# A change to a kernel

A Trainium2 kernel in raw Bass. Each change is traced through the code before it is run; then its result is given, and at the end why.

## The inputs

From the reference program:

~~~python
D_MODEL = 1024
BATCH = 1
SEQ = 1024
DEPTH = 2
GRID_W = 64
CTX_LEN = 256
ATT_HEADS = 8
ATT_KV_HEADS = 2
ATT_HEAD_DIM = 64
ATT_WIDTH = ATT_HEADS * ATT_HEAD_DIM
KV_WIDTH = ATT_KV_HEADS * ATT_HEAD_DIM
WINDOW = 128
BLOCK = 128
ROPE_BASE = 10000.0
M_HEADS = 4
M_HEAD_DIM = 128
M_WIDTH = M_HEADS * M_HEAD_DIM
CONV_K = 5
CHUNK = 128
N_DIR = 2
MIX_WIDTH = ATT_WIDTH + M_WIDTH
EPS = 1e-6
SPLIT_SIZES = (ATT_WIDTH, KV_WIDTH, KV_WIDTH, ATT_WIDTH, M_WIDTH, M_WIDTH, M_WIDTH, M_WIDTH, M_WIDTH, N_DIR * M_HEADS, N_DIR * M_HEADS)
IN_COLS = 2 * ATT_WIDTH + 2 * KV_WIDTH + 5 * M_WIDTH + 2 * N_DIR * M_HEADS
DEPTH_2 = 1
MIX_WIDTH_2 = D_MODEL
N_MIXERS = 4
GROUP_WIDTH = MIX_WIDTH_2 // N_MIXERS
ATT_HEADS_2 = 4
ATT_VDIM = GROUP_WIDTH // ATT_HEADS_2
ATT_QK = ATT_VDIM // 2
Q_BLOCK = 128
CONV_WIDTH = 31
CONV_GROUPS = 4
FNET_GROUPS = 4
SGU_CHUNK = 128
SGU_GROUPS = 4
D_FF = 4 * D_MODEL
A_COLS = 3 * GROUP_WIDTH
B_COLS = 2 * GROUP_WIDTH
C_COLS = GROUP_WIDTH
def setup_inputs(seed=0):
    out = dict(first_inputs(seed))
    for name, value in second_inputs(seed + 1).items():
        if name != "x":
            out[name + "_2"] = value
    return out
def setup_inputs(seed=0):
    import zlib
    import numpy as np
    out = dict(_drawn_inputs(seed))
    spreads = {}
    factors = {'norm_g': 4.315, 'conv_b': 24.695, 'sink': 8.0, 'head_g': 5.747}
    for name, (base, spread) in spreads.items():
        noise = np.random.default_rng([zlib.crc32(name.encode()), seed]).standard_normal(out[name].shape)
        drawn = base * np.exp(spread * noise) if base else spread * noise
        out[name] = __import__('jax').numpy.asarray(drawn.astype(out[name].dtype))
    for name, factor in factors.items():
        out[name] = (out[name] * factor).astype(out[name].dtype)
    return out
~~~

## The kernel

This version passes the check below. Parts that the changes do not touch are left out, as marked.

~~~python
from contextlib import ExitStack
import numpy as np
import concourse.bass as bass
from concourse import mybir
F32 = mybir.dt.float32
BF16 = mybir.dt.bfloat16
F16 = mybir.dt.float16
F32R = mybir.dt.float32r
ACT = mybir.ActivationFunctionType
ALU = mybir.AluOpType
AX_X = mybir.AxisListType.X
P = 128
D_MODEL = 1024
KT = D_MODEL // P
SEQ, CTX = 1024, 256
NX, NC = SEQ // P, CTX // P
NTOK = SEQ + CTX
NTILE = NX + NC
DEPTH = 2
HEADS, KV, DH = 8, 2, 64
MH, MD = 4, 128
MW = MH * MD
# ... lines 23 to 38 left out
SMALL = 3264
# ... lines 40 to 42 left out
        self.sem, self.base, self.n = sem, 0, 0
# ... lines 44 to 49 left out
def host_constants():
# ... lines 51 to 99 left out
    high, low = np.repeat([1, 1, 0, 0], 32), np.repeat([0, 0, 1, 1], 32)
    rows, four = np.arange(P)[:, None, None], np.arange(4)[None, :, None]
# ... lines 102 to 104 left out
    high, low = np.repeat([1, 0, 1, 0], 32), np.repeat([0, 1, 0, 1], 32)
    out["rep"] = np.concatenate([rep_q, np.stack([copy * high, copy * low], 1).astype(f)[:, None]], 1)
    return out
def pairs(eng, n, body):
    for t in range(2):
        body(t, t)
    with eng.Fori(1, n) as i:
        for u in range(2):
            body(2 * i + u, u)
def host_layout(inputs):
    f = np.float32
    def rows(w):
        return w.reshape(w.shape[0] // P, P, w.shape[1]).transpose(1, 0, 2)
# ... lines 118 to 120 left out
    def spread(v):
        return np.broadcast_to(v[None], (P,) + v.shape)
    i = {k: np.asarray(v) for k, v in inputs.items()}
    o = dict(host_constants())
# ... lines 125 to 132 stand in the diff
    for d in range(2):
# ... lines 134 to 138 left out
    cut = np.cumsum((HEADS * DH, KV * DH, KV * DH, HEADS * DH, MW, MW, MW, MW, MW, 2 * MH, 2 * MH))
    w_tm, w_ft = [[] for _ in TM_WIDTH], []
    for w in i["w_in"]:
        aq, ak, av, az, mq, mk, mv, mo, mz, mi, mf, _ = np.split(w, cut, 1)
# ... lines 143 to 145 left out
        w_ft.append(np.stack([rows(m) for m in [ak] + q + sum([np.split(m, 4, 1) for m in (az, mq, mk)], [])]))
# ... lines 147 to 168 left out
        at = DH * (g % 2)
# ... lines 170 to 175 left out
def build(nc, A, out):
    with ExitStack() as ctx:
        def sb(name, shape, dt=F32):
            return ctx.enter_context(nc.sbuf_tensor(f"{name}_sb", shape, dt))
        ident = sb("ident", [P, P])
        rot = sb("rot", [P, P])
        small = sb("small", [P, SMALL])
# ... lines 183 to 186 left out
        scc = sb("scc", [P, KT, 2])
        mod = sb("mod", [P, 2, 2 * KT])
        norm_g = sb("norm_g", [P, DEPTH, KT])
        mod_scale = sb("mod_scale", [P, 2, KT])
        pick = small[:, 1024 + 3 * NTILE * 36:][:, 0:2 * P].rearrange("p (v m) -> p v m", v=2)
        gate_rows = small[:, 0:D_MODEL]
# ... lines 193 to 211 left out
        ARENA = 47700
        arena = sb("arena", [P, ARENA])
        arena_at = nc.sbuf_base - 4 * ARENA
        XH, XL, V_TM, TW, TS = 0, 10240, 20480, 22016, 38400
        QT, KR, CST, ROWS, TRIG, ROPE, ACC = 26112, 31232, 33920, 36504, 39064, 41112, 42904
# ... lines 217 to 222 left out
        def part(at, *shape):
            n = int(np.prod(shape))
            assert at + n <= ARENA, (at, shape)
            return shaped(arena[:, at:at + n], shape)
# ... lines 227 to 230 left out
        def apart(name, at, *shape):
            n = int(np.prod(shape))
            assert at + n <= ARENA, (at, shape)
            return shaped(nc.alloc_sbuf_tensor_at(f"{name}_sb", [P, n], F32, offset=arena_at + 4 * at)[:, :], shape)
# ... lines 235 to 250 stand in the diff
        q_t = part(QT, 4, NTILE, P)
# ... lines 252 to 290 left out
        gate, gate_c, final_g = part(ACC, D_MODEL), part(ACC + 1024, D_MODEL), part(ACC + 1024, D_MODEL)
        sq_junk = part(ROWS, D_MODEL)
        sq_last = part(ROWS + 1024, D_MODEL)
        ps = ctx.enter_context(nc.psum_tensor("ps", [P, 8, 512], F32))
# ... lines 295 to 376 left out
        x_dram = [A["xall"]] + [dram(f"x_{l + 1}", [NTILE, P, D_MODEL]) for l in range(DEPTH)]
        def layer_tiles(l):
            return NTILE if l < DEPTH - 1 else NX
        def first_block_layer(l, block, sems):
            def sem(name):
                sems.append(nc.alloc_semaphore(name=f"{name}_{l}"))
                return sems[-1]
# ... lines 384 to 387 left out
            const_ld = sem("const_ld")
            CONSTS = [(ident[:, :], "ident"), (rot[:, :], "rot"), (sel[:, :, :], "sel"), (tri[:, :, :], "tri"),
                      (cc[:, :, :], "cc"), (pick[64:66, :, :], "pick"), (norm_g[:, :, :], "norm_g"),
                      (conv_w[:, :, :, :], "conv_w"), (conv_b[:, :, :], "conv_b"), (gate_b[:, :, :], "gate_b"),
# ... lines 392 to 405 stand in the diff
            pads = sem_per_layer("pads")
# ... lines 407 to 432 left out
            p_w, p_fg = sem_per_layer("p_w"), sem_per_layer("p_fg")
# ... lines 434 to 440 stand in the diff
                    body(b, b, WIN, WIN)
                with eng.Fori(1, NX // 2 - 1) as i:
# ... lines 443 to 448 left out
            def tm_products():
                made = []
# ... lines 451 to 454 left out
            def tm_evacuated(i):
                of = tm_products()
# ... lines 457 to 459 left out
            def mlstm_steps(step, ctx_outputs):
                for j in range(NTILE):
                    tiles = (NX + j, NTILE - 1 - j) if j < NC else (j - NC, NX - 1 - (j - NC))
                    after = None if j == NTILE - 1 else NX + j + 1 if j < NC - 1 else j + 1 - NC
                    step(j, tiles, ctx_outputs or j >= NC, after, ctx_outputs or j >= NC - 1)
            @block.sync
            def _(sp):
# ... lines 467 to 484 stand in the diff
                    def store(i, b, t):
                        evacuated, n = tm_evacuated(i)
                        to, width = targets[b](t)
                        sp.wait_ge(evacuated, n)
# ... lines 489 to 500 stand in the diff
                                sp.dma_start(ft_raw[n % 2], A["w_ft"][l, n - 1]).then_inc(ft_w[l][n % 2], 16)
                        if i >= 3:
                            store(i - 3, *made[i - 3])
                    for i in range(TM_ALL - 3, TM_ALL):
                        store(i, *made[i])
                def ft(l):
                    sp.wait_ge(nt_tr, NTILE)
                    sp.dma_start(cos_t, A["cos"]).then_inc(ft_trig[l], 16)
                    sp.dma_start(sin_t, A["sin"]).then_inc(ft_trig[l], 16)
# ... lines 510 to 531 left out
                def mlstm(l):
# ... lines 533 to 537 left out
                    def step(j, tiles, outputs, next_tile, next_outputs):
# ... lines 539 to 544 left out
                        if j == 1:
                            sp.wait_ge(a_out[l], nt)
                            sp.dma_start(w_out, A["w_out"][l]).then_inc(p_w[l], 16)
                    mlstm_steps(step, nt > NX)
                def output(l):
                    nt = layer_tiles(l)
                    if l == DEPTH - 1:
                        sp.dma_start(final_g, A["final_g"]).then_inc(p_fg[l], 16)
                    sp.wait_ge(m_h[l], 2 * nt)
                    sp.wait_ge(m_del[l], 2 * NTILE)
                    sp.wait_ge(m_w[l], 2 * nt)
# ... lines 556 to 562 stand in the diff
                        sp.dma_start(x_dram[l + 1][t], x_new[u]).then_inc(p_store[l][u], 16)
                    def next_loads(t, u):
                        sp.wait_ge(p_hz[l], t + 1)
# ... lines 566 to 584 stand in the diff
                norm_tm(l)
                ft(l)
                attention(l)
                mlstm(l)
# ... lines 589 to 610 stand in the diff
                                           start=True, stop=True)
                    mm.then_inc(gt_mm, 1)
                def norm_tm(l):
                    def turn(t):
                        u = t % 2
                        pe.wait_ge(nt_xs, t + 1)
                        if t >= 2:
                            pe.wait_ge(nt_ev_act, t - 1)
                            pe.wait_ge(nt_ev_dve, t - 1)
                        for k in range(KT):
                            mm = pe.transpose(ps[:, 2 * u + k // 4, (k % 4) * P:(k % 4 + 1) * P],
                                              xt[t % 3][:, k * P:(k + 1) * P], ident[:, :])
# ... lines 623 to 629 stand in the diff
                            pe.wait_ge(*tm_evacuated(i - 4))
                        for k in range(KT):
                            at, hi, lo = ps[:, 4 + i % 4, 0:TM_WIDTH[b]], xn_hi[:, k, t, :], xn_lo[:, k, t, :]
                            pe.matmul(at, hi, tm_hi[b][:, k, :], start=k == 0, stop=False)
# ... lines 634 to 648 stand in the diff
                        pe.wait_ge(*tm_evacuated(i))
                    pe.wait_ge(nt_ev_act, NTILE)
                    pe.wait_ge(nt_ev_dve, NTILE)
# ... lines 652 to 655 left out
                    def tile(n, ntok):
# ... lines 657 to 660 left out
                        for c, at in enumerate(range(0, ntok, 512)):
                            size = min(512, ntok - at)
                            for k in range(KT):
                                to, hi, lo = ps[:, 3 * u + c, 0:size], ft_hi[u][:, k, :], ft_lo[u][:, k, :]
# ... lines 665 to 836 left out
                def output(l):
                    nt = layer_tiles(l)
                    def turn(t, u):
                        pe.wait_ge(p_hz[l], t + 1)
                        if not isinstance(t, int) or t >= 2:
                            pe.wait_ge(p_ev[l], t - 1)
                        for j in range(MH):
                            mm = pe.transpose(ps[:, 4 + u, j * P:(j + 1) * P], h_z[u][:, j * P:(j + 1) * P], ident[:, :])
                        mm.then_inc(p_tr[l], 1)
# ... lines 846 to 856 left out
                    def product(t, u):
                        pe.wait_ge(p_ev[l], t + 1)
                        pe.wait_ge(p_att[l], t - 1)
                        pe.wait_ge(p_gated[l], t - 1)
                        for c in range(2):
                            for k in range(KT):
# ... lines 863 to 868 stand in the diff
                    pe.wait_ge(m_h[l], 2 * nt)
                    pe.wait_ge(m_c[l], 2 * NTILE)
                    turn(0, 0)
                    turn(1, 1)
# ... lines 873 to 888 stand in the diff
# ... lines 889 to 892 left out
            def _(dve):
                def bcast(col, n):
                    return col.unsqueeze(2).to_broadcast([col.shape[0], col.shape[1], n])
                def setup():
# ... lines 897 to 899 left out
# ... lines 900 to 905 stand in the diff
                    dve.tensor_scalar(stat[:, 1, c:c + 1], stat[:, 0, c:c + 1], 1.0 / D_MODEL, EPS, ALU.mult, ALU.add).then_inc(nt_ms, 1)
                    dve.wait_ge(nt_rs, t + 1)
                    dve.tensor_scalar(xt[t % 3], xt[t % 3], stat[:, 2, c:c + 1], None, ALU.mult).then_inc(nt_xs, 1)
# ... lines 909 to 931 stand in the diff
                    dve.wait_ge(gt_mm, 1)
                    dve.wait_ge(mqk_out[0], 16 * MH)
                    for v in range(n_v):
# ... lines 935 to 952 stand in the diff
                            dve.wait_ge(tm_out[i % 4], 16 * (i // 4))
                        got = ps[:, 4 + i % 4, :]
                        if b == 1:
                            ins = dve.tensor_copy(tm_st[i % 4], got)
                        else:
                            dve.tensor_copy(tm_st[i % 4][:, 0:MD], got[:, 0:MD])
# ... lines 959 to 982 stand in the diff
# ... lines 983 to 987 left out
                def low_ft(n):
                    u = n % 2
                    dve.wait_ge(ft_w_hi, n)
                    dve.tensor_tensor(ft_lo[u], ft_raw[u], ft_hi[u].bitcast(F32), ALU.subtract).then_inc(ft_w_lo, 1)
# ... lines 992 to 1147 left out
                    def rows(g):
                        return slice(g * DH, (g + 1) * DH)
# ... lines 1150 to 1240 left out
                def output(l):
                    nt = layer_tiles(l)
                    def heads_norm(t, u):
# ... lines 1244 to 1253 left out
                    def residual(t, u, gate):
# ... lines 1255 to 1262 left out
                        dve.tensor_tensor(x_new[u], gated, x_in[u], ALU.add).then_inc(p_new[l], 1)
                        if l == DEPTH - 1:
                            dve.wait_ge(f_sq, t + 1)
                            dve.tensor_scalar(stat[:, 1, 4:5], stat[:, 0, 4:5], 1.0 / D_MODEL, EPS, ALU.mult, ALU.add).then_inc(f_ms, 1)
                            dve.wait_ge(f_rs, t + 1)
                            dve.scalar_tensor_tensor(out=x_new[u], in0=x_new[u], scalar=stat[:, 2, 4:5], in1=final_g,
                                                     op0=ALU.mult, op1=ALU.mult).then_inc(f_x, 1)
                    if l == DEPTH - 1:
# ... lines 1271 to 1287 stand in the diff
                mlstm(l)
                output(l)
            @block.scalar
            def _(act):
                def modulation():
                    if l == 0:
                        act.wait_ge(const_ld, CONST_ALL)
                        act.activation(scc[:, :, :], cc[:, :, :], ACT.Silu).then_inc(silu_c, 1)
                def high_tm(b):
                    act.wait_ge(tm_w[b], 16)
                    act.activation(tm_hi[b], tm_raw[b], ACT.Copy).then_inc(tm_w_hi, 1)
                def high_ft(n):
                    u = n % 2
                    act.wait_ge(ft_w[l][u], 16 * ((n + 1) // 2))
                    act.activation(ft_hi[u], ft_raw[u], ACT.Copy).then_inc(ft_w_hi, 1)
                def norm_tm(l):
                    def squares(t):
                        act.wait_ge(nt_ld[t % 3], 16 * (t // 3) + 16)
# ... lines 1306 to 1324 stand in the diff
                            act.wait_ge(tm_out[i % 4], 16 * (i // 4))
                        if b == 0:
                            ins = act.activation(tm_st[i % 4], ps[:, 4 + i % 4, :], ACT.Silu)
# ... lines 1328 to 1348 stand in the diff
                            evacuate(i, b)
# ... lines 1350 to 1631 left out
            def sem(name):
                sems.append(nc.alloc_semaphore(name=f"{name}_{number}"))
                return sems[-1]
# ... lines 1635 to 1666 left out
            xn_hi, xn_lo = sem("xn_hi"), sem("xn_lo")
# ... lines 1668 to 1684 left out
                def load_x(t, u):
                    if not isinstance(t, int) or t >= 2:
                        sp.wait_ge(x_ld[u], 8 * (t - u) if not isinstance(t, int) else 16 * (t // 2))
                    sp.dma_start(x_res[:, t, :], x_dram[DEPTH][t]).then_inc(x_ld[u], 16)
# ... lines 1689 to 1715 left out
                def next_loads(g, u):
                    sp.wait_ge(up_mm, FT * g)
                    load_up(g + 1, 1 - u)
                    sp.wait_ge(dn_mm, 16 * g)
                    load_down(g)
# ... lines 1721 to 1736 left out
                def store(t, u):
                    sp.wait_ge(out_ready, t + 1)
                    sp.dma_start(out[t], out_s[u]).then_inc(out_st[u], 16)
# ... lines 1740 to 2019 left out
                def scale_rows(n, xs, t, u):
                    s = norm_sems[n]
                    mean_square(n, t)
                    dve.wait_ge(s["rs"], t + 1)
                    if not isinstance(t, int) or t >= 2:
                        dve.wait_ge(s["tr"], t - 1)
                    dve.tensor_scalar(xs[u], x_res[:, t, :], stat[:, 2, bass.ds(t, 1)], None, ALU.mult).then_inc(s["xs"], 1)
# ... lines 2027 to 2134 left out
                    def residual(t, u):
                        dve.wait_ge(wo_mm, t + 1)
                        dve.tensor_tensor(x_res[:, t, :], x_res[:, t, :], ps_flat[:, 2048 + 1024 * u:3072 + 1024 * u], ALU.add).then_inc(x_add, 1)
# ... lines 2138 to 2225 left out
                def high(t):
                    s = norm_sems["2"]
                    act.wait_ge(s["ev_act"], t + 1)
                    act.wait_ge(s["ev_dve"], t + 1)
                    for n in range(2):
                        ins = act.activation(xn2_hi[n][:, :, bass.ts(t, P)], xn2_raw[:, 4 * n:4 * n + 4, bass.ts(t, P)], ACT.Copy)
                    ins.then_inc(xn_hi, 1)
# ... lines 2233 to 2296 left out
                    def evacuate(s, h):
                        act.wait_ge(d_t, s + 1)
                        act.activation(w_t[h % 2].rearrange("p n q -> p (n q)"), ps_flat[:, 2048:3072], ACT.Copy).then_inc(d_t_act, 1)
# ... lines 2300 to 2427 left out
                    def low(t):
                        pool.wait_ge(xn_hi, t + 1)
                        for n in range(2):
                            cols = bass.ts(t, P)
                            ins = pool.tensor_tensor(xn2_lo[n][:, :, cols], xn2_raw[:, 4 * n:4 * n + 4, cols], xn2_hi[n][:, :, cols].bitcast(F32),
                                                     ALU.subtract)
                        ins.then_inc(xn_lo, 1)
# ... lines 2435 to 2493 left out
~~~

## The check

Each version is built for the chip and then run in the instruction-level simulator with its race detector on. The run must end, and the outputs must be finite and agree with the reference within bounds. A version can fail by a data race, a semaphore race, a deadlock, NaN or inf, wrong values, a read of memory that it has not written, or a refusal by the build. The simulator fills memory that was never written with NaN and refuses most reads of bytes that still belong to an earlier tile.

## Change 1, to the kernel above

~~~diff
--- before.py
+++ after.py
@@ -125,8 +125,12 @@
     o["wmask"] = (o["wmask"].view(np.uint32) >> 16).astype(np.uint16)
     o["xall"] = np.concatenate([i["x"][0], i["ctx"][0]], 0).reshape(NTILE, P, D_MODEL)
     o["cc"] = np.stack([cols(i["c"][0]), cols(i["c_ctx"])], 2)
-    o["w_ada"] = np.stack([np.stack([rows(w[:, 512 * b:512 * b + 512]) for b in range(6)]) for w in i["w_ada"]])
-    o["b_ada"] = np.broadcast_to(i["b_ada"][None], (2,) + i["b_ada"].shape)
+    o["w_ada"] = i["w_ada"].reshape(DEPTH, KT, P, 3 * D_MODEL)
+    b_ada = np.zeros((DEPTH, P, 2, 512), f)
+    for n in range(6):
+        for v in range(2):
+            b_ada[:, 32 * (n % 4) + v, n // 4] = i["b_ada"][:, 512 * n:512 * (n + 1)]
+    o["b_ada"] = b_ada
     o["norm_g"], o["conv_b"], o["head_g"] = cols(i["norm_g"]), cols(i["conv_b"]), cols(i["head_g"])
     o["conv_w"] = cols(i["conv_w"]).transpose(0, 1, 3, 2)
     gate = np.zeros((36, DEPTH, 2), f)
@@ -235,16 +239,19 @@
         xn_hi, xn_lo = rounded("xn1_hi", XH, KT, NTILE, P), rounded("xn1_lo", XL, KT, NTILE, P)
         xn_hi_flat, xn_lo_flat = [x.rearrange("p k t n -> p k (t n)") for x in (xn_hi, xn_lo)]
         v_tm = part(V_TM, NTILE + 2, P)
-        ada_w = [part(XH + 4096 * u, KT, 512) for u in range(2)]
-        ada_b, mod_rows = arena[0:2, XL:XL + 3 * D_MODEL], arena[0:2, XL + 3 * D_MODEL:XL + 5 * D_MODEL]
+        ada_first = ([part(XL + 2048 * u, 2 * D_MODEL) for u in range(4)], [part(TW + at, D_MODEL) for at in (3072, 7168)],
+                     small[:, 1024:2048].rearrange("p (n m) -> p n m", n=2), part(XL + 9216, 512))
+        ada_late = [part(ROWS + 2048 + 2048 * u, 2 * D_MODEL) for u in range(2)]
+        ada_next = (ada_late, [w[:, 0:D_MODEL] for w in ada_late], part(ACC + 2048, 2, 512), part(ACC + 3072, 512))
         tm_raw = [part(TW + 8192 * (b % 2), KT, n) for b, n in enumerate(TM_WIDTH)]
         tm_lo = [rounded(f"tm_lo{b}", TW + 8192 * (b % 2), KT, n) for b, n in enumerate(TM_WIDTH)]
         tm_hi = [rounded(f"tm_hi{b}", TW + 8192 * (b % 2) + 4096, KT, n) for b, n in enumerate(TM_WIDTH)]
         xt = [part(TS + 1024 * u, D_MODEL) for u in range(3)]
-        xf = [apart(f"xf{u}", TS + 3072 + 1024 * u, KT, P) for u in range(2)]
+        xm = [apart(f"xm{u}", TS + 3072 + 2048 * u, KT, 2 * P) for u in range(2)]
+        x_hat = part(XH, KT, NTILE, P)
         gates_tm = part(TS + 3072, NTILE, 4, 32)
-        junk = part(TS + 5120, D_MODEL)
-        tm_st = [part(TS + 6144 + 512 * u, MW) for u in range(4)]
+        junk = part(V_TM, D_MODEL)
+        tm_st = [part(TS + 7168 + 512 * u, MW) for u in range(4)]
         ft_raw = [part(TW + 2048 * u, KT, P) for u in range(2)]
         ft_lo = [rounded(f"ft_lo{u}", TW + 2048 * u, KT, P) for u in range(2)]
         ft_hi = [rounded(f"ft_hi{u}", TW + 2048 * u + 1024, KT, P) for u in range(2)]
@@ -392,14 +399,17 @@
                       (head_g[:, :, :], "head_g"), (sink[:, :, :], "sink")]
             CONST_ALL = 16 * len(CONSTS)
             setup_dve = sem("setup_dve")
-            ada_ld, ada_use = [sem(f"ada_ld{u}") for u in range(2)], sem("ada_use")
-            silu_c, ada_b_ld, ada_row = sem("silu_c"), sem("ada_b_ld"), sem("ada_row")
-            mod_tr, mod_col, ada_done = sem("mod_tr"), sem("mod_col"), sem("ada_done")
+            silu_c = sem("silu_c")
+            def ada_sems(when, bufs):
+                made = {n: sem(f"ada_{n}_{when}") for n in ("use", "b_ld", "row", "tr", "mod")}
+                return {**made, "ld": [sem(f"ada_ld{u}_{when}") for u in range(bufs)]}
+            ada_own = ada_sems("own", 4) if l == 0 else None
+            ada_after = ada_sems("after", 2) if l < DEPTH - 1 else None
             gt_mm, gt_ev = sem("gt_mm"), sem("gt_ev")
             tm_w, tm_w_hi, tm_w_lo = [sem(f"tm_w{b}") for b in range(4)], sem("tm_w_hi"), sem("tm_w_lo")
             nt_ld = [sem(f"nt_ld{u}") for u in range(3)]
             nt_sq, nt_ms, nt_rs, nt_xs, nt_tr = [sem(n) for n in ("nt_sq", "nt_ms", "nt_rs", "nt_xs", "nt_tr")]
-            nt_ev_act, nt_ev_dve, nt_hi, nt_lo = [sem(n) for n in ("nt_ev_act", "nt_ev_dve", "nt_hi", "nt_lo")]
+            nt_ev_act, nt_ev_dve, nt_mod, nt_hi, nt_lo = [sem(n) for n in ("nt_ev_act", "nt_ev_dve", "nt_mod", "nt_hi", "nt_lo")]
             tm_mm, tm_ev_act, tm_ev_dve = sem("tm_mm"), sem("tm_ev_act"), sem("tm_ev_dve")
             tm_out = [sem(f"tm_out{u}") for u in range(4)]
             gt_zero = sem("gt_zero")
@@ -434,7 +444,7 @@
             p_x, p_o, p_z, p_store = [sem_per_slot(n) for n in ("p_x", "p_o", "p_z", "p_store")]
             p_sig, p_sum, p_hg, p_sq, p_ms, p_rs, p_hn, p_hz, p_tr, p_ev, p_att, p_mm, p_gated, p_new = [sem_per_layer(n) for n in (
                 "p_sig", "p_sum", "p_hg", "p_sq", "p_ms", "p_rs", "p_hn", "p_hz", "p_tr", "p_ev", "p_att", "p_mm", "p_gated", "p_new")]
-            f_sq, f_ms, f_rs, f_x = sem("f_sq"), sem("f_ms"), sem("f_rs"), sem("f_x")
+            f_sq, f_ms, f_rs, f_x = [sem(n) for n in ("f_sq", "f_ms", "f_rs", "f_x")] if l == DEPTH - 1 else 4 * [None]
             def query_blocks(eng, body):
                 nt = layer_tiles(l)
                 for b in range(2):
@@ -467,18 +477,36 @@
                 if l == 0:
                     for view, name in CONSTS:
                         sp.dma_start(view, A[name]).then_inc(const_ld, 16)
+                def load_main(of, s, bufs, k):
+                    n = len(bufs)
+                    if k >= n:
+                        sp.wait_ge(s["use"], k - n + 1)
+                    sp.dma_start(bufs[k % n], A["w_ada"][of, k][:, 0:2 * D_MODEL]).then_inc(s["ld"][k % n], 16)
+                def load_gate(of, s, bufs, k):
+                    sp.wait_ge(s["use"], KT + max(0, k - 1))
+                    sp.dma_start(bufs[k % 2], A["w_ada"][of, k][:, 2 * D_MODEL:]).then_inc(s["ld"][k % 2], 16)
+                def load_x(t):
+                    if t >= 3:
+                        sp.wait_ge(nt_tr, t - 2)
+                    sp.dma_start(xt[t % 3], x_dram[l][t]).then_inc(nt_ld[t % 3], 16)
                 def modulation():
-                    sp.dma_start(ada_b, A["b_ada"][:, l, :]).then_inc(ada_b_ld, 16)
-                    for n in range(6):
-                        if n >= 2:
-                            sp.wait_ge(ada_use, n - 1)
-                        sp.dma_start(ada_w[n % 2], A["w_ada"][l, n]).then_inc(ada_ld[n % 2], 16)
-                        if n == 1:
-                            for u in range(3):
-                                sp.dma_start(xt[u], x_dram[l][u]).then_inc(nt_ld[u], 16)
-                            sp.dma_start(tm_raw[0], A["w_tm0"][l]).then_inc(tm_w[0], 16)
+                    for t in range(3):
+                        load_x(t)
+                    if l == 0:
+                        sp.dma_start(ada_first[2], A["b_ada"][l]).then_inc(ada_own["b_ld"], 16)
+                        for k in range(4):
+                            load_main(l, ada_own, ada_first[0], k)
+                    sp.dma_start(tm_raw[0], A["w_tm0"][l]).then_inc(tm_w[0], 16)
+                    if l == 0:
+                        for k in range(4, KT):
+                            load_main(l, ada_own, ada_first[0], k)
+                            load_x(k - 1)
                 def norm_tm(l):
+                    if l == 0:
+                        load_x(7)
                     sp.dma_start(tm_raw[1], A["w_tm1"][l]).then_inc(tm_w[1], 16)
+                    for t in range(8 if l == 0 else 3, NTILE):
+                        load_x(t)
                     targets = (lambda t: (z_dram[l][t], MW), lambda t: (o_dram[l][t], MW),
                                lambda t: (mv_dram[l][t, :, 0:3, :].rearrange("p h d -> p (h d)"), 3 * MD),
                                lambda t: (mv_dram[l][t, :, 3, :], MD))
@@ -489,12 +517,11 @@
                         sp.dma_start(to, tm_st[i % 4][:, 0:width]).then_inc(tm_out[i % 4], 16)
                     made = tm_products()
                     for i, (b, t) in enumerate(made):
-                        if b == 0 and t + 3 < NTILE:
-                            sp.wait_ge(nt_tr, t + 1)
-                            sp.dma_start(xt[t % 3], x_dram[l][t + 3]).then_inc(nt_ld[t % 3], 16)
                         if t == 0 and b in (1, 2):
                             sp.wait_ge(tm_mm, i)
                             sp.dma_start(tm_raw[b + 1], A[f"w_tm{b + 1}"][l]).then_inc(tm_w[b + 1], 16)
+                        if l == 0 and b == 1 and t < KT:
+                            load_gate(l, ada_own, ada_first[1], t)
                         if t == 0 and b == 3:
                             sp.wait_ge(tm_mm, i)
                             for n in (1, 2):
@@ -556,7 +583,7 @@
                     def load(t, u):
                         sp.dma_start(o_in[u], o_dram[l][t]).then_inc(p_o[l][u], 16)
                         sp.dma_start(z_in[u], z_dram[l][t]).then_inc(p_z[l][u], 16)
-                    def load_x(t, u):
+                    def load_in(t, u):
                         sp.dma_start(x_in[u], x_dram[l][t]).then_inc(p_x[l][u], 16)
                     def store(t, u):
                         sp.wait_ge(p_new[l], t + 1) if l == 0 else sp.wait_ge(f_x, t + 1)
@@ -566,19 +593,32 @@
                         load(t + 2, u)
                     for t in range(2):
                         load(t, t)
-                        load_x(t, t)
+                        load_in(t, t)
+                    if l < DEPTH - 1:
+                        sp.dma_start(ada_next[2], A["b_ada"][l + 1]).then_inc(ada_after["b_ld"], 16)
+                        for k in range(2):
+                            load_main(l + 1, ada_after, ada_next[0], k)
                     next_loads(0, 0)
-                    with sp.Fori(0, NX // 2 - 2) as i:
-                        for u in range(2):
-                            next_loads(2 * i + u + 1, 1 - u)
-                            store(2 * i + u, u)
-                            load_x(2 * i + u + 2, u)
+                    for t in range(NX - 4):
+                        next_loads(t + 1, 1 - t % 2)
+                        if l < DEPTH - 1:
+                            if t < 3:
+                                load_main(l + 1, ada_after, ada_next[0], 2 * t + 2)
+                                load_main(l + 1, ada_after, ada_next[0], 2 * t + 3)
+                            else:
+                                for k in range(2):
+                                    load_gate(l + 1, ada_after, ada_next[1], k)
+                        store(t, t % 2)
+                        load_in(t + 2, t % 2)
                     for t in range(NX - 4, nt):
+                        if l < DEPTH - 1 and t < NX - 1:
+                            for k in (2 * (t - 3), 2 * (t - 3) + 1):
+                                load_gate(l + 1, ada_after, ada_next[1], k)
                         if t + 3 < nt:
                             next_loads(t + 1, (t + 1) % 2)
                         store(t, t % 2)
                         if t + 2 < nt:
-                            load_x(t + 2, t % 2)
+                            load_in(t + 2, t % 2)
                     for u in range(2):
                         sp.wait_ge(p_store[l][u], 16 * (nt // 2))
                 modulation()
@@ -589,22 +629,28 @@
                 output(l)
             @block.tensor
             def _(pe):
-                def modulation():
-                    if l == 0:
-                        pe.wait_ge(silu_c, 1)
-                        pe.wait_ge(const_ld, CONST_ALL)
-                    for n in range(6):
-                        pe.wait_ge(ada_ld[n % 2], 16 * (n // 2 + 1))
-                        for k in range(KT):
-                            mm = pe.matmul(ps[0:2, n, :], scc[:, k, :], ada_w[n % 2][:, k, :], start=k == 0, stop=k == KT - 1)
-                        mm.then_inc(ada_use, 1)
-                    pe.wait_ge(ada_row, 4)
-                    for f in range(2 * KT):
-                        mm = pe.transpose(ps[:, 6, 2 * f:2 * f + 2], mod_rows[:, f * P:(f + 1) * P], ident[0:2, 0:2])
-                    mm.then_inc(mod_tr, 1)
+                def ada_main(s, bufs, k, bank):
+                    n = len(bufs)
+                    pe.wait_ge(s["ld"][k % n], 16 * (k // n) + 16)
+                    for j in range(4):
+                        mm = pe.matmul(ps[32 * j:32 * j + 2, bank, :], scc[:, k, :], bufs[k % n][:, 512 * j:512 * (j + 1)],
+                                       start=k == 0, stop=k == KT - 1)
+                    mm.then_inc(s["use"], 1)
+                def ada_gate(s, bufs, k, bank):
+                    pe.wait_ge(s["ld"][k % 2], 16 * (KT // len(s["ld"])) + 16 * (k // 2) + 16)
+                    for j in range(2):
+                        mm = pe.matmul(ps[32 * j:32 * j + 2, bank, :], scc[:, k, :], bufs[k % 2][:, 512 * j:512 * (j + 1)],
+                                       start=k == 0, stop=k == KT - 1)
+                    mm.then_inc(s["use"], 1)
+                def ada_turn(s, rows, bank):
+                    pe.wait_ge(s["row"], 5)
+                    for f in range(4):
+                        mm = pe.transpose(ps[:, bank, f * P:(f + 1) * P], rows[:, f * P:(f + 1) * P], ident[:, :])
+                    mm.then_inc(s["tr"], 1)
                 def spread_gates(l):
                     pe.wait_ge(ft_ev[l], F_TILES)
-                    pe.wait_ge(ada_row, 6)
+                    if l == 0:
+                        pe.wait_ge(ada_own["row"], 7)
                     for v in range(2 if l < DEPTH - 1 else 1):
                         for n in range(2):
                             mm = pe.matmul(ps[:, 4 + 2 * v + n, :], pick[64:66, v, :], gate_rows[64:66, 512 * n:512 * (n + 1)],
@@ -623,7 +669,7 @@
                         mm.then_inc(nt_tr, 1)
                     def product(i, b, t):
                         if b == 0:
-                            pe.wait_ge(nt_lo, t + 1)
+                            pe.wait_ge(nt_lo, t // 2 + 1)
                         if t == 0:
                             pe.wait_ge(tm_w_lo, b + 1)
                         if i >= 4:
@@ -634,15 +680,32 @@
                             pe.matmul(at, hi, tm_lo[b][:, k, :], start=False, stop=False)
                             mm = pe.matmul(at, lo, tm_hi[b][:, k, :], start=False, stop=k == KT - 1)
                         mm.then_inc(tm_mm, 1)
-                    pe.wait_ge(ada_done, 1)
-                    turn(0)
-                    turn(1)
+                    if l == 0:
+                        pe.wait_ge(const_ld, CONST_ALL)
+                        turn(0)
+                        turn(1)
+                        pe.wait_ge(silu_c, 1)
+                        ada_main(ada_own, ada_first[0], 0, 6)
+                        turn(2)
+                        for k in range(1, 5):
+                            ada_main(ada_own, ada_first[0], k, 6)
+                        for k in range(5, KT):
+                            turn(k - 2)
+                            ada_main(ada_own, ada_first[0], k, 6)
+                        ada_turn(ada_own, ada_first[3], 7)
+                        turned_x = 6
+                    else:
+                        for t in range(3):
+                            turn(t)
+                        turned_x = 3
                     for i, (b, t) in enumerate(tm_products()):
-                        if b == 0 and t + 2 < NTILE:
-                            turn(t + 2)
+                        if b == 0 and t + turned_x < NTILE:
+                            turn(t + turned_x)
                         if b == 1 and t == 0:
-                            pe.wait_ge(nt_lo, NTILE)
+                            pe.wait_ge(nt_lo, NTILE // 2)
                         product(i, b, t)
+                        if l == 0 and b == 1 and 1 <= t <= KT:
+                            ada_gate(ada_own, ada_first[1], t - 1, 0)
                 def ft(l):
                     nt = layer_tiles(l)
                     for i in range(TM_ALL - 4, TM_ALL):
@@ -863,6 +926,16 @@
                                 mm = pe.matmul(ps[:, 2 * u + c, :], mix_st[u][:, k, :], w_out[:, k, 512 * c:512 * (c + 1)],
                                                start=k == 0, stop=k == KT - 1)
                         mm.then_inc(p_mm[l], 1)
+                    def modulation(t):
+                        if l < DEPTH - 1:
+                            if t < 4:
+                                for k in (2 * t, 2 * t + 1):
+                                    ada_main(ada_after, ada_next[0], k, 6)
+                            elif t < 8:
+                                if t == 4:
+                                    ada_turn(ada_after, ada_next[3], 7)
+                                for k in (2 * t - 8, 2 * t - 7):
+                                    ada_gate(ada_after, ada_next[1], k, 6)
                     pe.wait_ge(p_w[l], 16)
                     for t in range(2):
                         first_half(t, t)
@@ -873,16 +946,12 @@
                     second_half(0, 0)
                     second_half(1, 1)
                     turn(2, 0)
-                    last = NX // 2 if nt > NX else NX // 2 - 1
-                    with pe.Fori(1, last) as i:
-                        turn(2 * i + 1, 1)
-                        product(2 * i, 0)
-                        turn(2 * i + 2, 0)
-                        product(2 * i + 1, 1)
-                    turn(nt - 1, 1)
-                    product(nt - 2, 0)
-                    product(nt - 1, 1)
-                modulation()
+                    modulation(0)
+                    for t in range(2, nt):
+                        if t + 1 < nt:
+                            turn(t + 1, (t + 1) % 2)
+                        product(t, t % 2)
+                        modulation(t - 1)
                 norm_tm(l)
                 ft(l)
                 spread_gates(l)
@@ -900,6 +969,29 @@
                     dve.wait_ge(const_ld, CONST_ALL)
                     dve.tensor_copy(ident_bf[:, :], ident[:, :]).then_inc(setup_dve, 1)
                     dve.tensor_scalar(neg_sink[:, :, :], sink[:, :, :], -1.0, None, ALU.mult).then_inc(setup_dve, 1)
+                def rows_of(s, of, rows, bias, bank):
+                    dve.memset(rows, 0.0).then_inc(s["row"], 1)
+                    dve.wait_ge(s["row"], 1)
+                    dve.wait_ge(s["b_ld"], 16)
+                    dve.wait_ge(s["use"], KT)
+                    for j in range(4):
+                        at = slice(32 * j, 32 * j + 2)
+                        dve.tensor_tensor(rows[at, :], ps[at, bank, :], bias[at, 0, :], ALU.add).then_inc(s["row"], 1)
+                def columns_of(s, of, bank):
+                    dve.wait_ge(s["tr"], 1)
+                    if of == 0:
+                        dve.wait_ge(const_ld, CONST_ALL)
+                    got = ps[:, bank, :].rearrange("p (f j v) -> p v j f", f=4, j=4)
+                    dve.tensor_copy(mod[:, :, :].rearrange("p v (j f) -> p v j f", j=4), got[:, 0:2]).then_inc(s["mod"], 1)
+                    dve.wait_ge(s["mod"], 1)
+                    dve.scalar_tensor_tensor(out=mod_scale[:, :, :], in0=mod[:, :, KT:2 * KT], scalar=1.0,
+                                             in1=norm_g[:, of, :].unsqueeze(1).to_broadcast([P, 2, KT]), op0=ALU.add, op1=ALU.mult).then_inc(s["mod"], 1)
+                def gate_rows_of(s, bias, bank):
+                    dve.wait_ge(s["use"], 2 * KT)
+                    for j in range(2):
+                        at = slice(32 * j, 32 * j + 2)
+                        dve.tensor_tensor(gate_rows[64:66, 512 * j:512 * (j + 1)], ps[at, bank, :], bias[at, 1, :], ALU.add)\
+                            .then_inc(s["row"], 1)
                 def scale_rows(t):
                     c = t % 8
                     dve.wait_ge(nt_sq, t + 1)
@@ -909,23 +1001,6 @@
                 def low_tm(b):
                     dve.wait_ge(tm_w_hi, b + 1)
                     dve.tensor_tensor(tm_lo[b], tm_raw[b], tm_hi[b].bitcast(F32), ALU.subtract).then_inc(tm_w_lo, 1)
-                def modulation():
-                    for t in range(3):
-                        scale_rows(t)
-                    low_tm(0)
-                    dve.wait_ge(ada_b_ld, 16)
-                    for n in range(6):
-                        dve.wait_ge(ada_use, n + 1)
-                        to = mod_rows[:, 512 * n:512 * (n + 1)] if n < 4 else gate_rows[64:66, 512 * (n - 4):512 * (n - 3)]
-                        dve.tensor_tensor(to, ps[0:2, n, :], ada_b[:, 512 * n:512 * (n + 1)], ALU.add).then_inc(ada_row, 1)
-                    dve.wait_ge(mod_tr, 1)
-                    if l == 0:
-                        dve.wait_ge(const_ld, CONST_ALL)
-                    got = ps[:, 6, 0:4 * KT].rearrange("p (k v) -> p v k", v=2)
-                    dve.tensor_copy(mod[:, :, :], got).then_inc(mod_col, 1)
-                    dve.wait_ge(mod_col, 1)
-                    dve.scalar_tensor_tensor(out=mod_scale[:, :, :], in0=mod[:, :, KT:2 * KT], scalar=1.0,
-                                             in1=norm_g[:, l, :].unsqueeze(1).to_broadcast([P, 2, KT]), op0=ALU.add, op1=ALU.mult).then_inc(ada_done, 1)
                 def spread_gates(l):
                     n_v = 2 if l < DEPTH - 1 else 1
                     dve.wait_ge(ft_mm[l], F_TILES)
@@ -935,18 +1010,23 @@
                         ins = dve.tensor_copy((gate, gate_c)[v], ps_flat[:, 2048 + 1024 * v:3072 + 1024 * v])
                     ins.then_inc(gt_ev, 1)
                 def norm_tm(l):
-                    def modulate(t):
-                        u, v = t % 2, int(t >= NX)
+                    def keep(t):
                         dve.wait_ge(nt_tr, t + 1)
-                        if t >= 2:
-                            dve.wait_ge(nt_lo, t - 1)
-                        for k in range(4, KT):
-                            ins = dve.tensor_scalar(xf[u][:, k, :], ps[:, 2 * u + 1, (k - 4) * P:(k - 3) * P],
+                        dve.tensor_copy(x_hat[:, 4:8, t, :], ps[:, 2 * (t % 2) + 1, :].rearrange("p (k n) -> p k n", k=4)).then_inc(nt_ev_dve, 1)
+                    def modulate(p):
+                        v = int(2 * p >= NX)
+                        dve.wait_ge(nt_ev_act, 2 * p + 2)
+                        dve.wait_ge(nt_ev_dve, 2 * p + 2)
+                        if p >= 2:
+                            dve.wait_ge(nt_lo, p - 1)
+                        for k in range(KT):
+                            ins = dve.tensor_scalar(xm[p % 2][:, k, :].rearrange("p (t n) -> p t n", t=2), x_hat[:, k, 2 * p:2 * p + 2, :],
                                                     mod_scale[:, v, k:k + 1], mod[:, v, k:k + 1], ALU.mult, ALU.add)
-                        ins.then_inc(nt_ev_dve, 1)
-                    def low(t):
-                        dve.wait_ge(nt_hi, t + 1)
-                        dve.tensor_tensor(xn_lo[:, :, t, :], xf[t % 2], xn_hi[:, :, t, :].bitcast(F32), ALU.subtract).then_inc(nt_lo, 1)
+                        ins.then_inc(nt_mod, 1)
+                    def low(p):
+                        dve.wait_ge(nt_hi, p + 1)
+                        dve.tensor_tensor(xn_lo[:, :, 2 * p:2 * p + 2, :].rearrange("p k t n -> p k (t n)"), xm[p % 2],
+                                          xn_hi[:, :, 2 * p:2 * p + 2, :].rearrange("p k t n -> p k (t n)").bitcast(F32), ALU.subtract).then_inc(nt_lo, 1)
                     def evacuate(i, b, t):
                         dve.wait_ge(tm_mm, i + 1)
                         if i >= 4:
@@ -959,24 +1039,60 @@
                             dve.tensor_copy(v_tm[:, t + 1 if t < NX else t + 2, :], got[:, MD:MD + P])
                             ins = dve.tensor_copy(gates_tm[:, t, :, 0:MH], got[:, MD + P:MD + P + 4 * MH].rearrange("p (n h) -> p n h", n=4))
                         ins.then_inc(tm_ev_dve, 1)
+                    if l == 0:
+                        for t in range(3):
+                            scale_rows(t)
+                        for t in range(3):
+                            keep(t)
+                        for t in range(3, 6):
+                            scale_rows(t)
+                            keep(t)
+                        low_tm(0)
+                        rows_of(ada_own, 0, ada_first[3], ada_first[2], 6)
+                        columns_of(ada_own, 0, 7)
+                        dve.wait_ge(ada_own["mod"], 2)
+                        modulate(0)
+                        scale_rows(6)
+                        low(0)
+                        keep(6)
+                        scale_rows(7)
+                        modulate(1)
+                        low(1)
+                        for t in range(7, NTILE):
+                            keep(t)
+                            if t + 1 < NTILE:
+                                scale_rows(t + 1)
+                            if t < 9:
+                                modulate(t - 5)
+                                low(t - 5)
+                        modulate(4)
+                        low(4)
+                        low_tm(1)
+                    else:
+                        scale_rows(0)
+                        scale_rows(1)
+                        for t in range(NTILE):
+                            if t + 2 < NTILE:
+                                scale_rows(t + 2)
+                            keep(t)
+                            if t == 0:
+                                low_tm(0)
+                            if t % 2:
+                                modulate(t // 2)
+                                low(t // 2)
+                            if t == 6:
+                                low_tm(1)
+                    dve.wait_ge(nt_lo, NTILE // 2)
                     dve.memset(v_tm[:, 0, :], 0.0)
                     dve.memset(v_tm[:, NX + 1, :], 0.0).then_inc(pads[l], 1)
-                    modulate(0)
-                    for t in range(NTILE):
-                        if t + 1 < NTILE:
-                            modulate(t + 1)
-                        low(t)
-                        if t + 3 < NTILE:
-                            scale_rows(t + 3)
-                        if t == 5:
-                            low_tm(1)
-                    dve.wait_ge(nt_lo, NTILE)
                     dve.memset(gates_tm, 0.0).then_inc(gt_zero, 1)
                     for i, (b, t) in enumerate(tm_products()):
                         if b == 1:
                             evacuate(i, b, t)
                             if t == 4:
                                 low_tm(2)
+                            if l == 0 and t == 9:
+                                gate_rows_of(ada_own, ada_first[2], 0)
                         if b == 2 and t == 4:
                             low_tm(3)
                         if b == 3:
@@ -1271,17 +1387,18 @@
                         dve.wait_ge(p_fg[l], 16)
                     for t in range(3):
                         heads_norm(t, t % 2)
-                    def tile(t, u):
-                        heads_norm(t + 3, 1 - u)
-                        residual(t, u, gate)
-                    pairs(dve, NX // 2 - 2, tile)
-                    for t in range(NX - 4, nt):
+                    for t in range(nt):
                         if t + 3 < nt:
                             heads_norm(t + 3, (t + 3) % 2)
+                        if l < DEPTH - 1 and t == 4:
+                            rows_of(ada_after, l + 1, ada_next[3], ada_next[2], 6)
+                        if l < DEPTH - 1 and t == 5:
+                            columns_of(ada_after, l + 1, 7)
                         residual(t, t % 2, gate if t < NX else gate_c)
+                    if l < DEPTH - 1:
+                        gate_rows_of(ada_after, ada_next[2], 6)
                 if l == 0:
                     setup()
-                modulation()
                 norm_tm(l)
                 ft(l)
                 attention(l)
@@ -1306,19 +1423,12 @@
                         if t > 0:
                             act.wait_ge(nt_sq, t)
                         act.activation(junk, xt[t % 3], ACT.Square, accum_out=stat[:, 0, t % 8:t % 8 + 1]).then_inc(nt_sq, 1)
-                    def modulate(t):
-                        u, v = t % 2, int(t >= NX)
+                    def keep(t):
                         act.wait_ge(nt_tr, t + 1)
-                        if t >= 2:
-                            act.wait_ge(nt_lo, t - 1)
-                        for k in range(4):
-                            ins = act.activation(xf[u][:, k, :], ps[:, 2 * u, k * P:(k + 1) * P], ACT.Identity,
-                                                 bias=mod[:, v, k:k + 1], scale=mod_scale[:, v, k:k + 1])
-                        ins.then_inc(nt_ev_act, 1)
-                    def high(t):
-                        act.wait_ge(nt_ev_act, t + 1)
-                        act.wait_ge(nt_ev_dve, t + 1)
-                        act.activation(xn_hi[:, :, t, :], xf[t % 2], ACT.Copy).then_inc(nt_hi, 1)
+                        act.activation(x_hat[:, 0:4, t, :], ps[:, 2 * (t % 2), :].rearrange("p (k n) -> p k n", k=4), ACT.Copy).then_inc(nt_ev_act, 1)
+                    def high(p):
+                        act.wait_ge(nt_mod, p + 1)
+                        act.activation(xn_hi[:, :, 2 * p:2 * p + 2, :].rearrange("p k t n -> p k (t n)"), xm[p % 2], ACT.Copy).then_inc(nt_hi, 1)
                     def evacuate(i, b):
                         act.wait_ge(tm_mm, i + 1)
                         if i >= 4:
@@ -1328,21 +1438,46 @@
                         else:
                             ins = act.activation(tm_st[i % 4][:, 0:3 * MD], ps[:, 4 + i % 4, 0:3 * MD], ACT.Copy)
                         ins.then_inc(tm_ev_act, 1)
+                    nt = layer_tiles(l)
                     for t in range(3):
                         squares(t)
-                    high_tm(0)
-                    act.wait_ge(ada_done, 1)
-                    nt = layer_tiles(l)
-                    for t in range(NTILE + 2):
-                        if t < NTILE:
-                            modulate(t)
-                            high(t)
+                    if l == 0:
+                        for t in range(3):
+                            keep(t)
+                        for t in range(3, 6):
+                            squares(t)
+                            keep(t)
+                        high_tm(0)
+                        for t in range(6, 9):
+                            squares(t)
+                        high(0)
+                        keep(6)
+                        squares(9)
+                        high(1)
+                        for t in range(7, NTILE):
+                            keep(t)
+                            evacuate(t - 7, 0)
+                            if t < 9:
+                                high(t - 5)
+                        high(4)
+                        high_tm(1)
+                        for t in range(3, nt):
+                            evacuate(t, 0)
+                    else:
+                        for t in range(NTILE):
+                            keep(t)
                             if t + 3 < NTILE:
                                 squares(t + 3)
-                            if t == 4:
+                            if t == 0:
+                                high_tm(0)
+                            if t % 2:
+                                high(t // 2)
+                            if t == 5:
                                 high_tm(1)
-                        if 2 <= t < nt + 2:
-                            evacuate(t - 2, 0)
+                            if t >= 4:
+                                evacuate(t - 4, 0)
+                        for t in range(NTILE - 4, nt):
+                            evacuate(t, 0)
                     high_tm(2)
                     for i, (b, t) in enumerate(tm_products()):
                         if b == 2:
~~~

### Trace

1. Hunks in order, no judgement.
 - Host layout: `w_ada` becomes [DEPTH, KT, P, 3072]. `b_ada` becomes [DEPTH, P, 2, 512], with rows at partition 32·(n%4)+v.
 - Arena: `ada_first` puts main buffers at XL, rows at XL+9216, gate buffers at TW+3072 and TW+7168, and bias in `small[:,1024:2048]`. `ada_next` uses ROWS+2048, ACC+2048 and ACC+3072. `xm`, `x_hat`, `junk` and `tm_st` are new or moved.
 - Semaphores: `ada_own` has 4 load semaphores and `ada_after` has 2. `nt_mod` is new.
 - SP: `load_main`, `load_gate` and `load_x` are new, and the output loop is unrolled with layer-1 loads in it.
 - PE: `ada_main`, `ada_gate` and `ada_turn` use banks 6, 7 and 0. `output` gains `modulation(t)`.
 - DVE: `rows_of`, `columns_of` and `gate_rows_of` are new; norm works in pairs; the output loop is unrolled.
 - ACT: `keep`, `high(p)` and a new norm order.

2. Layout values. Row block j, fold f and column p of `rows` hold weight column 512j+128f+p. The transpose puts them at bank column 128f+32j+v, and `"p (f j v) -> p v j f"` maps this to mod index 4j+f. The bias rows use n%4=j, n//4=0 for the first 2048 columns and n=4,5 for the gate. The values agree.

3. Arena spans. Main buffers cover 10240..18432 and rows 19456..19968, both inside `xn_lo`. The first `low(0)` follows `wait_ge(s["use"], KT)` and `wait_ge(s["tr"], 1)`, so both are dead by then. `tm_st` ends at 38400+7168+2048=47616, under 47700. `xm` covers 41472..45568 and meets `tm_st` exactly at its start. `gates_tm` lies over `xm`, and its memset follows `dve.wait_ge(nt_lo, NTILE // 2)`, which implies the last `high`.

4. `x_hat` shares bytes with `xn_hi`. Can `high(p)` overwrite columns not yet modulated? It writes only tiles 2p and 2p+1 after `act.wait_ge(nt_mod, p + 1)`, and modulate p read exactly those tiles. `xm[p%2]` is rewritten after `nt_lo >= p-1`, which implies that both `high` and `low` of p-2 are done. No overlap remains.

5. Own modulation, layer 0. PE issues turn 0, 1, main 0, turn 2, main 1..4, turn 3, main 5, turn 4, main 6, turn 5, main 7. SP issues main 4 (use 1), x3 (nt_tr 1), main 5 (use 2), x4, main 6 (use 3), x5, main 7 (use 4), x6 (nt_tr 4), x7 (nt_tr 5), x8 (nt_tr 6), x9 (nt_tr 7). Turn 6 comes before product 0 and needs `scale_rows(6)`, which follows `columns_of`. `columns_of` needs main 7 and `ada_turn`, and both precede turn 6. The chain runs through.

6. PSUM for that part. The main matmuls write M=2 rows at partitions 32j of bank 6. The Trainium skill's PSUM page states that a start flag clears bits per bank and 32-partition quadrant, so the four j groups do not clear one another. Product 2 (bank 6) and product 3 (bank 7) follow product 0's `nt_lo >= 1`, after DVE has finished with both banks. Bank 0 receives gate matmuls after `pe.wait_ge(nt_lo, NTILE // 2)`, so tile 8's keep is over.

7. Own gate buffers. TW+3072 and TW+7168 lie in tm_lo[0] and tm_hi[0], but beyond the 3072 words of tm 2. The loads follow `sp.wait_ge(tm_mm, i)` at b=1, t=0, so weight 0 is dead. Counts: ld[0] has 32 after mains 0 and 4, and `ada_gate` waits 32+16=48 for k=0. Gate 7 comes at t=8 and `gate_rows_of` at t=9. Row count: 1+4+2=7, which is what `spread_gates` waits for.

8. Layer 1 norm. Turns 0..2, then turn t+3 before product t. Load x9 needs nt_tr 7, that is turn 6 before product 3, and products 0..2 need `nt_lo` 2 and no store. `evacuate(4)` needs store 0, which SP reaches after x9. It progresses.

9. Layer 0 output, first trips (nt=10). SP issues load 0, 1, mains 0, 1, and `next_loads(0)` gives load 2. At t=0: load 3, mains 2, 3 (use 1, 2), store 0. PE supplies use 2 in `modulation(0)`. At t=1: load 4, mains 4, 5 (use 3, 4, from PE's trip t=2, `modulation(1)`). At t=2: load 5, mains 6, 7 (use 5, 6, from PE trip 3). Each needs only tiles already loaded.

10. SP t=3: `next_loads(4)` issues load 6, then `load_gate` 0 and 1 wait use 8. PE trip 4 gives it: turn 5, product 4, `modulation(3)` with mains 6, 7. Then store 3 and `load_in(5)`. use is now 8.

11. SP t=4: the second loop puts `load_gate(l + 1, ada_after, ada_next[1], k)` for k=2, 3 ahead of `next_loads(t + 1, ...)`. For k=2 the wait is `s["use"] >= KT + max(0, k - 1)` = 9. Only `ada_gate(0)` raises use from 8 to 9. Load 7 is issued by `next_loads(5)`, behind this wait; earlier calls reached only load 6.

12. Who runs `ada_gate(0)`? PE trip t=5: turn 6, product 5, `modulation(4)`. There `if t == 4: ada_turn(...)` comes first, with `pe.wait_ge(s["row"], 5)`. PE therefore needs five row increments before gate 0.

13. Who gives row 5? DVE at t=4: `heads_norm(t + 3, ...)`, that is `heads_norm(7)`, precedes `if l < DEPTH - 1 and t == 4: rows_of(...)`. Could `heads_norm(7)` finish without tile 7? Its body is left out. However, SP refills `o_in[u]` and `z_in[u]` only after `p_hz`, so they are inputs of the chain p_sig, p_hg, p_sq, p_ms, p_rs, p_hn, p_hz that the norm belongs to. Normalising tile 7 needs the tile-7 gates, hence load 7.

14. The cycle closes: SP at gate 2 waits for PE's gate 0, PE waits for DVE's rows, DVE waits for tile 7, and tile 7's load is behind SP's wait. These are program-order positions on in-order streams, so no schedule avoids it. Residuals before that point finish: residual 3 has `load_in(3)` from SP t=1, so DVE does arrive at `heads_norm(7)`.

15. Remaining places. `ada_after` load counts (64 after four mains per buffer, then 80 for gate 0) agree. Output-phase contents of ROWS+2048 and ACC+2048 depend on left-out lines, and no verdict is rested on them.

16. Weighing: norm and own modulation trace through, and no ordering gap shows in printed lines before layer 0's output. The wait ring of steps 11 to 13 is certain given that `heads_norm(7)` consumes tile 7. The forecast is that layer 0's output stops for ever with `use` at 8, as a deadlock.

Verdict before the run: it deadlocks (chance of passing: 5 in 100).

### Result

The version deadlocked.

~~~text
DeadlockException: Deadlock detected!
simulate(): machine quiescent with 31 timeline(s) still parked — deadlock:
  core 0 I-436: parked on SemWait { wait: SyncWait { sync_type: semaphore, id: 112, ant_name: Some("ada_use_after_0"), wait_mode: sem_ge_imm, wait_value: Some(9), wait_reg: None }, receive_overhead_ns: 0 }
  core 0 I-5368: parked on SemWait { wait: SyncWait { sync_type: semaphore, id: 114, ant_name: Some("ada_row_after_0"), wait_mode: sem_ge_imm, wait_value: Some(5), wait_reg: None }, receive_overhead_ns: 29 }
  core 0 I-7205: parked on SemWait { wait: SyncWait { sync_type: semaphore, id: 236, ant_name: Some("p_sig_0"), wait_mode: sem_ge_imm, wait_value: Some(8), wait_reg: None }, receive_overhead_ns: 11 }
  core 0 I-8250: parked on SemWait { wait: SyncWait { sync_type: semaphore, id: 231, ant_name: Some("p_o1_0"), wait_mode: sem_ge_imm, wait_value: Some(64), wait_reg: None }, receive_overhead_ns: 8 }
[cut]
~~~

## Trying a fix

Steps 11 to 14 found it: `ada_use_after_0` at 9 is SP's gate 2 wait, `ada_row_after_0` at 5 is PE's `ada_turn`, and `p_o1_0` at 64 is tile 7's missing fourth slot-1 load. `p_sig_0` at 8 is likely DVE's `heads_norm(7)`. `next_loads` must go first.

~~~diff
--- before.py
+++ after.py
@@ -612,9 +612,9 @@
                         load_in(t + 2, t % 2)
                     for t in range(NX - 4, nt):
+                        if t + 3 < nt:
+                            next_loads(t + 1, (t + 1) % 2)
                         if l < DEPTH - 1 and t < NX - 1:
                             for k in (2 * (t - 3), 2 * (t - 3) + 1):
                                 load_gate(l + 1, ada_after, ada_next[1], k)
-                        if t + 3 < nt:
-                            next_loads(t + 1, (t + 1) % 2)
                         store(t, t % 2)
                         if t + 2 < nt:
~~~

Load 7 now precedes the wait for use 9, so DVE reaches `rows_of` and PE runs gates 0 and 1. Loads 8 and 9 likewise precede the waits for 11 to 14, which PE trips 6 and 7 meet; residuals 4 and 5 need only earlier stores. Counts and buffers stay unchanged. The risk is a fault behind the deadlock, in the output-phase arena spans, banks 6 and 7 or the handover to layer 1, partly in left-out lines. Chance of passing: 80 in 100.

The patched version passed the check.

The pass confirms that the patch cures the fault: tile 7's load is issued before the gate wait. It was not run on a chip. `store` and `load_in` still stand behind the gate waits, and gates 2 to 7 give up their place ahead of `next_loads`. "need only earlier stores" is too narrow: a residual also reads `x_in[u]`, from `load_in`, and a product; the residual waits, like the `p_sig_0` reading, rest partly on left-out lines.

## Why change 1 failed

The rule is from the code: a queue that stops at a wait issues nothing behind it. Before the change, `next_loads` came first in each trip of the output loops that has one, and no modulation load stood on the queue there. The Trainium skill's debugging page lists an unsatisfiable set of semaphore waits as a usual cause of a hang, so a chip would likely hang too (not run).

The trace in hindsight. The forecast of a deadlock was right, and steps 11 to 13 decided it.

Step 13 inferred the need for tile 7 from the sync queue's `p_hz` wait, because the body of `heads_norm` is left out; the message bears it out. Step 7's 3072 words rest on `TM_WIDTH`, which is not printed, and step 15 rested nothing on the output-phase arena. The patched version passes the check with the same memory plan, which settles both for the simulator only.

To carry over. When prefetches are added to a queue that also feeds the main pipeline, write out, for each new wait, which engine gives the increment and whether that engine needs a load standing behind the wait on the same queue. Do it for every trip, including those where one loop hands over to the next.
